# A change to a kernel

A Trainium2 kernel in raw Bass. Each change is traced through the code before it is run; then its result is given, and at the end why.

## The inputs

From the reference program:

~~~python
D_MODEL = 1024
BATCH = 1
SEQ = 512
DEPTH = 1
HG_HEADS = 8
HG_DK = 128
HG_DV = D_MODEL // HG_HEADS
HG_KW = HG_HEADS * HG_DK
HG_VW = HG_HEADS * HG_DV
CHUNK = 64
CV_WIDTH = D_MODEL
CV_GROUPS = 8
CONV_K = 3
PROJ_WIDTHS = (HG_KW, HG_KW, HG_VW, HG_VW, CV_WIDTH, CV_WIDTH, CV_WIDTH, D_MODEL, D_MODEL)
PROJ_W = sum(PROJ_WIDTHS)
SPLIT_IDX = tuple(int(v) for v in np.cumsum(PROJ_WIDTHS)[:-1])
N_KEYS = 128
N_EXPERTS = N_KEYS * N_KEYS
PK_HEADS = 8
PK_DKEY = 256
PK_HALF = PK_DKEY // 2
PK_TOPK = 16
PEER_BLOCK = 128
PLE_DIM = 256
LN_EPS = 1e-5
RMS_EPS = 1e-6
ALPHA = (2.0 * DEPTH) ** 0.25
BETA = (8.0 * DEPTH) ** -0.25
kernel_name = "hybrid_hgrn2_shortconv_peer_deepnorm"
_drawn_inputs = setup_inputs
def setup_inputs(seed: int = 0) -> dict:
    key = jax.random.key(seed)
    ks = jax.random.split(key, 20)
    f32 = jnp.float32
    nrm = lambda k, shape, s: jax.random.normal(k, shape, f32) * s
    return {
        "x": nrm(ks[0], (BATCH, SEQ, D_MODEL), 1.0),
        "p": nrm(ks[1], (DEPTH, BATCH, SEQ, PLE_DIM), 1.0),
        "w_in": nrm(ks[2], (DEPTH, D_MODEL, PROJ_W), D_MODEL ** -0.5),
        "lb_param": nrm(ks[3], (DEPTH + 1, HG_KW), 0.5),
        "hg_norm_g": 1.0 + nrm(ks[4], (DEPTH, HG_VW), 0.02),
        "conv_w": nrm(ks[5], (DEPTH, CONV_K, CV_WIDTH), CONV_K ** -0.5),
        "conv_b": nrm(ks[6], (DEPTH, CV_WIDTH), 0.02),
        "w_branch_a": nrm(ks[7], (DEPTH, HG_VW, D_MODEL), BETA * HG_VW ** -0.5),
        "w_branch_b": nrm(ks[8], (DEPTH, CV_WIDTH, D_MODEL), BETA * CV_WIDTH ** -0.5),
        "w_out": nrm(ks[9], (DEPTH, D_MODEL, D_MODEL), BETA * D_MODEL ** -0.5),
        "ln1_g": 1.0 + nrm(ks[10], (DEPTH, D_MODEL), 0.02),
        "ln1_b": nrm(ks[11], (DEPTH, D_MODEL), 0.02),
        "pk_w_q": nrm(ks[12], (DEPTH, D_MODEL, PK_HEADS * PK_DKEY), D_MODEL ** -0.5),
        "pk_sub_keys": nrm(ks[13], (DEPTH, PK_HEADS, 2, N_KEYS, PK_HALF), PK_HALF ** -0.5),
        "pk_u": nrm(ks[14], (DEPTH, N_EXPERTS, D_MODEL), D_MODEL ** -0.5),
        "pk_v": nrm(ks[15], (DEPTH, N_EXPERTS, D_MODEL), BETA),
        "ln2_g": 1.0 + nrm(ks[16], (DEPTH, D_MODEL), 0.02),
        "ln2_b": nrm(ks[17], (DEPTH, D_MODEL), 0.02),
        "ple_w_gate": nrm(ks[18], (DEPTH, D_MODEL, D_MODEL), D_MODEL ** -0.5),
        "ple_w_proj": nrm(ks[19], (DEPTH, PLE_DIM, D_MODEL), PLE_DIM ** -0.5),
    }
def setup_inputs(seed=0):
    import zlib
    import numpy as np
    out = dict(_drawn_inputs(seed))
    spreads = {}
    factors = {'hg_norm_g': 5.348, 'conv_b': 4.018, 'ln2_g': 3.176, 'ln2_b': 3.194}
    for name, (base, spread) in spreads.items():
        noise = np.random.default_rng([zlib.crc32(name.encode()), seed]).standard_normal(out[name].shape)
        drawn = base * np.exp(spread * noise) if base else spread * noise
        out[name] = __import__('jax').numpy.asarray(drawn.astype(out[name].dtype))
    for name, factor in factors.items():
        out[name] = (out[name] * factor).astype(out[name].dtype)
    return out
~~~

## The kernel

This version passes the check below. Parts that the changes do not touch are left out, as marked.

~~~python
from contextlib import ExitStack
import concourse.bass as bass
import numpy as np
from concourse import mybir
P = 128
F32 = mybir.dt.float32
F32R = mybir.dt.float32r
U32 = mybir.dt.uint32
ALU = mybir.AluOpType
ACT = mybir.ActivationFunctionType
AX_X = mybir.AxisListType.X
CW = 2 * P
def build(nc, x, x_t, p_t, w_a, w_in, vec_cols, w_branch_a, w_branch_b, w_out,
          ln1_g, ln1_b, pk_w_q, sub_keys_t, pk_uv, ln2_g, ln2_b, ple_w_gate, ple_w_proj, out):
    SEQ, D = x.shape[1], x.shape[2]
    TB = SEQ // P
    KT = D // P
    HEADS = 8
    CH = 64
    PKH = sub_keys_t.shape[1] // 2
    NK = sub_keys_t.shape[2]
    TOPK = 16
    ALPHA = 2.0 ** 0.25
    LN_EPS, RMS_EPS = 1e-5, 1e-6
    PLE = p_t.shape[2] * P
    UV, DR = 6, 4
    ITEMS = TB * PKH
    BLOCK_ROWS = TOPK * PKH
# ... lines 29 to 32 left out
    with ctx:
        K = 1024
        at = nc.sbuf_base + (-nc.sbuf_base) % 64
# ... lines 36 to 49 left out
        oT = place("oT", [KT, SEQ], F32, o_mix)
# ... lines 51 to 60 left out
        Z_SLOT = (6, 0, 2)
        def slot(i):
            if i < 4:
# ... lines 64 to 69 stand in the diff
        w_lo = place("w_lo", [2, KT, P], F32R, o_w + 8 * K)
        def scratch(name, shape, offset, dt=F32):
            return place(name, shape, dt, offset)
# ... lines 73 to 128 left out
        scores = place("scores", [2, PKH, SEQ], F32, o_xt)
# ... lines 130 to 132 left out
        qhT = [small("qhT0", [2, P]), place("qhT1", [2, SEQ - P], F32, o_mix + 16 * K)]
# ... lines 134 to 142 left out
        x1T0 = ycT[:, :, 0:P]
# ... lines 144 to 148 left out
        w_ple = place("w_ple", [PLE // P, D], F32, o_raw + 16 * K)
# ... lines 150 to 175 left out
        B = [psum[:, i, :] for i in range(8)]
        x_cur = psum[:, 2:4, :].rearrange("p a d -> p (a d)")
        def sem(name):
            return ctx.enter_context(nc.semaphore(name))
        x_in = [sem(f"x_in{b}") for b in range(TB)]
        zh_done, zl_done, zk_done = sem("zh_done"), sem("zl_done"), sem("zk_done")
        xT_in = sem("xT_in")
# ... lines 183 to 189 stand in the diff
        xt_in = [sem(f"xt_in{i}") for i in range(len(X_PARTS))]
        xh_done, xl_done = sem("xh_done"), sem("xl_done")
        hi_done, lo_done, unit_done = sem("hi_done"), sem("lo_done"), sem("unit_done")
# ... lines 193 to 207 left out
        t_done = sem("t_done")
# ... lines 209 to 223 left out
        gate_in, ple_in, ln2_in, p_in = sem("gate_in"), sem("ple_in"), sem("ln2_in"), sem("p_in")
# ... lines 225 to 233 left out
        TK0_DIFF = 21
        STEPS = 15
        def search_rows(i):
# ... lines 237 to 244 stand in the diff
        QUERY0_ROW = {4: 0, 5: 4, 6: 14, 7: 24}
# ... lines 246 to 270 stand in the diff
        SHARED = [r for r in range(ROWS) if shared(r)]
        SHARED_LAG = 1
        JOBS_FIRST = OUT_ROW[-1]
        ACC_ROW = [BLOCK_ROWS * b + t for b, t in enumerate((BLOCK_ROWS - 2, 118, 44, 44))]
        def shared_to(b):
            return len([q for q in SHARED if q < BLOCK_ROWS * (b + 1)])
        def v_count(r):
            return min(r + 1, ROWS - 1) - len([q for q in SHARED if q <= r])
        def v_reader(r):
            if r in SHARED:
# ... lines 281 to 287 stand in the diff
            for r in range(ROWS):
                if r == MERGE_R:
                    last[MERGE_UV] = r - ROWS
                if r == BLOCK_ROWS:
                    del last[MERGE_UV]
                if r == QUERY_R:
                    for n, i in enumerate(QUERY_UV):
# ... lines 295 to 301 left out
            return uv[UV_SLOT[r]]
        def row_loaded(r):
# ... lines 304 to 312 stand in the diff
        C_ROW = [2 * BLOCK_ROWS + 46 + 2 * n for n in range(4 * KT)]
        X1_ROW = BLOCK_ROWS * (TB - 1) + 36
# ... lines 315 to 334 left out
        LOADS = [(("a", hp, j), j) for hp in range(HEADS // 2) for j in range(4)]
        LOADS += [(("z", m, i), Z_SLOT[m % 3] + i) for m in range(len(Z_PARTS)) for i in range(2)]
        LOADS += [(("branch0", n, i), (0, 2, 8, 10)[n] + i) for n in range(4) for i in range(2)]
        LOADS += [(("out0", 0, i), 4 + i) for i in range(2)]
# ... lines 339 to 354 stand in the diff
            BANK.append(bk)
        for m in range(len(Z_PARTS)):
            if m == 5:
                use(3, "ut", 0)
                use(6, "cbt", 0)
            if m == 7:
                use(7, "ut", 1)
            if m == 8:
                use(4, "cbt", 1)
            use(Z_BANK[m], "z", m)
        use(5, "branch0", 0)
        use(6, "branch0", 1)
        use(7, "branch0", 2)
        use(4, "branch0", 3)
        for kh in range(2):
            use(5 + kh, "mixt", kh)
        use(7, "out0", 0)
        use(4, "out0", 1)
        UNIT_BANK = (0, 1, 4, 5)
        use(UNIT_BANK[0], "unit", 0)
        for kh in range(2):
            use(2 + kh, "turn", 0, 0, kh)
        for h in range(4):
            if h == 1:
                use(UNIT_BANK[1], "unit", 1)
            for i in range(4):
                use(2 + i % 2 if h == 0 and i >= 2 else 6 + i % 2, "query", 0, h, i)
        for r in range(UNIT_END[-1] + 1):
            for h in range(4, PKH):
                for i in range(4):
                    if r == QUERY0_ROW[h] + 2 * (i // 2):
                        use(6 + i % 2, "query", 0, h, i)
# ... lines 387 to 400 stand in the diff
                return Z_PARTS[u[1]][0] == CC
            if u[0] == "unit":
                return UNITS[u[1]][0] in (CC, CB)
            if u[0] == "query":
                return u[1:3] == (0, 0) and u[3] >= 2
            return u[0] in ("ut", "cbt", "branch0", "mixt", "out0", "merge", "out")
        def bank(r):
            return BANK[r]
        def t_reader(r):
            vector = by_vector_engine(USES[r])
            n = len([u for u in USES[:r + 1] if by_vector_engine(u) == vector])
            return (t_dve if vector else t_act), n
# ... lines 413 to 421 left out
        def z_read(n):
            m, kq = divmod(n, ZQ)
            return (t_done, USE[TILES[m]] + 1) if kq == ZQ - 1 else (zk_done, (ZQ - 1) * m + kq + 1)
        def last_in(bk):
            return max(r for r in range(len(USES)) if bank(r) == bk)
        def chunk_end(m):
# ... lines 428 to 433 stand in the diff
                src = w_a[j, bass.ds(hp, 1)].rearrange("a p h k n -> p (a h) k n")
                sp.dma_start(raw_a[:, j], src).then_inc(raw_in[j], 16)
# ... lines 436 to 442 left out
            for j in range(4):
                sp.dma_start(raw_a[:, j, 1], w_a[j, 0, :, 1]).then_inc(raw_in[j], 16)
# ... lines 445 to 449 left out
            def fetch(src, *name):
                sp.dma_start(slot(SLOT[name]), src).then_inc(raw_in[SLOT[name]], 16)
# ... lines 452 to 472 left out
            def unit_fetch(n):
                sect, c = UNITS[2 * n]
                fetch(w_in[sect - CB, c // 2], "unit", n)
            sp.wait_ge(t_done, USE["branch0", 0] + 1)
            unit_fetch(0)
            unit_fetch(1)
# ... lines 479 to 481 left out
            for i, g in enumerate((ln1_g, ln1_b)):
                sp.dma_start(ln1[i], g[0].partition_broadcast(P).rearrange("p (k t) -> p k t", t=P)).then_inc(ln1_in, 16)
            sp.wait_ge(zl_done, ZQ * (ZT + 3))
            fetch(pk_w_q[0], "query", 0, 0)
            fetch(pk_w_q[1], "query", 0, 1)
# ... lines 487 to 499 stand in the diff
            def first_parts(n):
                if n < TB:
# ... lines 502 to 534 stand in the diff
                sp.wait_ge(x3_done, b + 1)
# ... lines 536 to 549 stand in the diff
            query_fetch(4)
            query_fetch(5)
            query_fetch(6)
            store(0)
            load_p(1)
            query_fetch(7)
# ... lines 556 to 559 left out
            for i, (d0, d1) in enumerate(LAST_PARTS):
# ... lines 561 to 564 left out
        def _(pool):
# ... lines 566 to 581 left out
            for r in range(ROWS):
# ... lines 583 to 587 left out
                if r == MERGE_R:
                    pool.wait_ge(t_done, USE["merge", 1, 3, 3] + 1)
                elif r == QUERY_R:
                    pool.wait_ge(t_done, USE["query", 1, PKH - 1, 1] + 1)
# ... lines 592 to 596 left out
        def _(act):
            def hi(n, s, kind_slot, half, loads):
                if isinstance(n, int) and n < 4:
                    act.wait_ge(first_in[kind_slot], 16)
                else:
                    act.wait_ge(raw_in[kind_slot], 16 * loads)
# ... lines 603 to 672 left out
            def zh(n):
                m, kq = divmod(n, ZQ)
                if kq == 0:
                    for i in range(2):
                        act.wait_ge(*loaded(*TILES[m], i))
# ... lines 678 to 687 left out
            def z_out(m):
# ... lines 689 to 694 left out
                elif sect == CHH:
                    if q > 0:
                        act.wait_ge(*t_reader(USE["z", 1]))
# ... lines 698 to 702 left out
                nc.scalar.activation(dst, B[bank(r)][:], f).then_inc(t_act, 1)
# ... lines 704 to 707 left out
            for k in range(KT):
                act.wait_ge(xt_in[[b > k for a, b in X_PARTS].index(True)], 16)
# ... lines 710 to 750 left out
            def yc_high(q):
                act.wait_ge(*t_reader(USE["cbt", q]))
# ... lines 753 to 758 left out
            def unit_out(n):
                sect, c = UNITS[n]
                r = USE["unit", n]
                act.wait_ge(t_done, r + 1)
                src = B[bank(r)][:, 0:SEQ - P]
# ... lines 764 to 771 left out
            def turn_out(pc, b):
                for kh in range(2):
                    r = USE["turn", pc, b, kh]
                    act.wait_ge(t_done, r + 1)
# ... lines 776 to 788 stand in the diff
                    r = USE["turn", 0, 0, k // 4]
                    if k % 4 == 0:
                        act.wait_ge(t_done, r + 1)
                    nc.scalar.activation(x1T0[:, k, :], B[bank(r)][:, k % 4 * P:k % 4 * P + P], ACT.Identity,
# ... lines 793 to 801 left out
            def x_current(b):
                if b == 0:
                    act.wait_ge(x1_done, 1)
                    for bk in (2, 3):
                        act.wait_ge(*t_reader(last_in(bk)))
                else:
                    act.wait_ge(dot_done, BLOCK_ROWS * b)
# ... lines 809 to 831 left out
            def tail_row(r):
                for h in range(4, PKH):
                    if r == QUERY0_ROW[h] + 1:
                        query_out(0, h, [0, 1])
                    if r == QUERY0_ROW[h] + 3:
                        query_out(0, h, [2, 3])
                for n in range(len(UNITS)):
                    if n >= EARLY and r == UNIT_END[n] + (1 if UNITS[n][0] == CHH else 3) and not by_vector_engine(("unit", n)):
                        unit_out(n)
                for b in range(1, TB):
                    if r == NORM_ROW[b] + 1:
# ... lines 843 to 854 stand in the diff
                    nc.scalar.activation(x2T[:, 4 * kh:4 * kh + 4, :].rearrange("p k t -> p (k t)"), B[6 + kh][:],
                                         ACT.Copy).then_inc(x2T_done, 1)
            def c_copy(n):
                act.wait_ge(c_mm, n + 1)
                if n == 0:
                    act.wait_ge(t_done, USE["query", 1, PKH - 1, 1] + 1)
# ... lines 861 to 887 left out
            query_out(0, 1)
            exps_of(0)
            x_current(0)
            query_out(0, 2)
            query_out(0, 3)
            for r in range(ROWS):
                row(r)
                if r % BLOCK_ROWS == BLOCK_ROWS - 1 and r < ROWS - 1:
                    x_current(r // BLOCK_ROWS + 1)
                for i, rows in SEARCH:
                    if r == rows[9] + (i > 1):
                        exps_of(i)
                tail_row(r)
                b, k = divmod(r - BLOCK_ROWS, BLOCK_ROWS)
# ... lines 902 to 910 stand in the diff
                    c_copy(C_ROW.index(r) // KT)
                if r in HI_ROW:
                    gate_hi(HI_ROW.index(r))
# ... lines 914 to 918 left out
            for i, (d0, d1) in enumerate(LAST_PARTS):
# ... lines 920 to 924 left out
        def _(dve):
# ... lines 926 to 1032 left out
            def u_of(q):
                r = USE["z", 3 * q + 1]
                dve.wait_ge(t_done, r + 1)
                dve.wait_ge(*t_reader(USE["z", 3 * q]))
                if q > 0:
                    dve.wait_ge(t_done, USE["ut", 0] + 1)
                V.tensor_tensor(u_tok[:], B[bank(r)][:], ch_tok[:], ALU.mult).then_inc(t_dve, 1)
# ... lines 1040 to 1060 left out
            def gate_conv0(q):
                r = USE["cbt", q]
                dve.wait_ge(t_done, r + 1)
                dve.wait_ge(*t_reader(USE["ut", q]))
                y = ycT[:, 4 * q:4 * q + 4, 0:P]
                V.tensor_tensor(y, y, B[bank(r)][:].rearrange("p (k t) -> p k t", t=P), ALU.mult).then_inc(t_dve, 1)
            def mix0(n):
# ... lines 1068 to 1071 left out
                dve.wait_ge(*t_reader(USE["z", 6 + n]))
                if ab == 0:
                    V.tensor_tensor(mix_tok[:, d], ga_tok[:, d], B[bank(r)][:], ALU.mult).then_inc(t_dve, 1)
                else:
                    V.tensor_tensor(gb_tok[:, d], gb_tok[:, d], B[bank(r)][:], ALU.mult).then_inc(t_dve, 1)
                    dve.wait_ge(*t_reader(r))
# ... lines 1078 to 1120 left out
            def conv_in(n):
# ... lines 1122 to 1125 left out
                dve.wait_ge(*t_reader(USE["unit", n - 2]))
                V.tensor_tensor(u[:, 2:], u[:, 2:], B[bank(r)][:, 0:SEQ - P], ALU.mult).then_inc(t_dve, 1)
                dve.wait_ge(*t_reader(r))
# ... lines 1129 to 1136 left out
            def conv_out(n):
# ... lines 1138 to 1141 left out
                V.tensor_tensor(ycT[:, c, P:], ycT[:, c, P:], B[bank(r)][:, 0:SEQ - P], ALU.mult).then_inc(t_dve, 1)
            def merge(pc, c, i):
                bs = blocks(pc)
# ... lines 1145 to 1149 left out
                if i == 0 and c == 0:
                    dve.wait_ge(*t_reader(USE["unit", len(UNITS) - 1]))
                V.scalar_tensor_tensor(out=g, in0=g, scalar=1.0, in1=B[bank(r)][:, 0:n],
                                       op0=ALU.add, op1=ALU.mult).then_inc(t_dve, 1)
                if i >= 2:
                    k = 2 * c + i - 2
                    dve.wait_ge(*t_reader(r))
                    V.tensor_tensor(gaT[:, k, t], gaT[:, k, t], gbT[:, k, t], ALU.add).then_inc(merged, 1)
            def residual(pc, c, b):
                r = USE["out", pc, c, b]
                if c == 0:
                    dve.wait_ge(x_in[b], 16)
                dve.wait_ge(t_done, r + 1)
                xs = x_of(b)[:, c * CW:(c + 1) * CW]
                V.scalar_tensor_tensor(out=xs, in0=xs, scalar=2.0 * ALPHA, in1=B[bank(r)][:, 0:CW],
                                       op0=ALU.mult, op1=ALU.add).then_inc(t_dve, 1)
# ... lines 1166 to 1186 left out
            def norm1_stats(b):
                dve.wait_ge(*t_reader(USE["out", 1, 3, b]))
# ... lines 1189 to 1191 left out
            def stats0(q):
                dve.wait_ge(*t_reader(USE["out0", q]))
# ... lines 1194 to 1204 left out
            def gained0():
                dve.wait_ge(ln1_in, 32)
                dve.wait_ge(t_done, USE["turn", 0, 0, 1] + 1)
# ... lines 1208 to 1220 left out
            def search(i, k):
                base = TK * (i - 1)
                s = i % 2
# ... lines 1224 to 1230 stand in the diff
                    for a in range(2):
                        dve.wait_ge(tk, base + 1 + a)
                        V.max_index(best_i[:, a, 0:8], best[:, a, 0:8], sc[:, a]).then_inc(tk, 1)
# ... lines 1234 to 1292 left out
            def search_first():
# ... lines 1294 to 1300 left out
                for a in range(2):
                    dve.wait_ge(t_done, USE["query", 0, 0, 2 + a] + 1)
# ... lines 1303 to 1333 left out
                for a in range(2):
                    dve.wait_ge(*t_reader(USE["query", 0, 0, 2 + a]))
# ... lines 1336 to 1355 left out
            def dot(r):
                if r % BLOCK_ROWS == 0:
                    dve.wait_ge(x1_cur, 2 * (r // BLOCK_ROWS) + 2)
# ... lines 1359 to 1372 left out
            def fin_sum(b):
                if b > 0:
                    dve.wait_ge(stored, 16 * b)
                for i in range(2):
# ... lines 1377 to 1379 left out
                    else:
                        dve.wait_ge(v_used, v_count(BLOCK_ROWS * (b + 1) - 1))
# ... lines 1382 to 1472 left out
            def tail_row(r):
                for n, (sect, c) in enumerate(UNITS):
# ... lines 1475 to 1480 left out
                    if sect == CB and r == UNIT_END[n] + 2:
                        conv_out(n)
# ... lines 1483 to 1491 stand in the diff
                    if r == NORM_ROW[b] + 1:
                        norm1_scale(b)
                    if r == NORM_ROW[b] + 2:
# ... lines 1495 to 1521 left out
            for r in range(ROWS):
# ... lines 1523 to 1534 left out
                for i, rows in SEARCH:
                    for k2 in range(STEPS):
                        if rows[k2] == r:
                            search(i, k2)
# ... lines 1539 to 1547 stand in the diff
                if r - 1 in HI_ROW:
                    gate_lo(HI_ROW.index(r - 1))
# ... lines 1550 to 1559 left out
        def _(pe):
            T = nc.tensor
# ... lines 1562 to 1576 left out
            def unit(n, s, bk):
# ... lines 1578 to 1585 left out
            def turn(g, s):
# ... lines 1587 to 1623 left out
            def mean_square(g):
# ... lines 1625 to 1627 left out
                T.matmul(B[4][:], ones[:], sq_lo[:], start=False, stop=True).then_inc(rms_done, 1)
# ... lines 1629 to 1658 left out
            def t_free(r):
                before = [q for q in range(r) if bank(q) == bank(r)]
                pe.wait_ge(*(t_reader(before[-1]) if before else AFTER_HEADS[bank(r)]))
# ... lines 1662 to 1680 left out
            def pair0(r, name, lhs):
                t_free(r)
                for i in range(2):
                    pe.wait_ge(*loaded(*name, i))
# ... lines 1685 to 1717 left out
            def unit_mm(n, k):
                r = USE["unit", n]
                if k == 0:
                    if n == 0:
                        pe.wait_ge(xT_in, 16)
                    pe.wait_ge(*loaded("unit", n // 2))
# ... lines 1724 to 1729 left out
            def merge(pc, c, i, ks=range(KT)):
                bs = blocks(pc)
# ... lines 1732 to 1736 left out
                for k in ks:
                    if k == 0:
                        pe.wait_ge(*loaded("merge", 2 * c + ab))
                        if c == 0 and i == 2:
                            pe.wait_ge(*t_reader(USE["unit", UNITS.index((CB, KT - 1))]))
# ... lines 1742 to 1746 left out
            def out_chunk(pc, c, b, ks=range(KT)):
                w = slot(SLOT["out", c])
                r = USE["out", pc, c, b]
                for k in ks:
                    if k == 0:
                        pe.wait_ge(*loaded("out", c))
                        pe.wait_ge(merged, KT)
                        t_free(r)
                    last = T.matmul(B[bank(r)][:, 0:CW], gaT[:, k, b * P:(b + 1) * P], w[:, k, :],
                                    start=(k == 0), stop=(k == KT - 1), skip_group_check=True)
                    if k == KT - 1:
                        last.then_inc(t_done, 1)
            def turn_x(pc, b):
                if b > 0:
                    pe.wait_ge(x1_done, b + 1)
                for kh in range(2):
                    if b == 0:
                        pe.wait_ge(x1n_done, kh + 1)
                    r = USE["turn", pc, b, kh]
                    t_free(r)
                    for k in range(4):
                        last = T.transpose(B[bank(r)][:, k * P:(k + 1) * P],
# ... lines 1769 to 1785 stand in the diff
                    last = T.matmul(B[bank(r)][:, 0:n], w[:, k, a * P:a * P + P], turned[:, k, :],
                                    start=(k == 0), stop=(k == KT - 1), skip_group_check=True)
# ... lines 1788 to 1794 stand in the diff
                    r = USE["query", pc, h, 2 + a]
# ... lines 1796 to 1802 stand in the diff
            def sum_v(r):
                b, k = divmod(r, BLOCK_ROWS)
                last_of_block = k == BLOCK_ROWS - 1 or r == ROWS - 2
                if r in FIRST and b > 0:
                    pe.wait_ge(acc_out, 2 * b)
                if r in FIRST and b == 0:
                    for bk in range(2):
                        pe.wait_ge(*t_reader(last_in(bk)))
# ... lines 1811 to 1813 left out
                for i in range(2):
                    last = T.matmul(B[i][:], diag[:, n % DR, :], row_uv(r)[:, D + i * 512:D + (i + 1) * 512],
# ... lines 1816 to 1824 left out
            def x2_turn(b):
                for kh in range(2):
# ... lines 1827 to 1832 left out
                    if b == 0:
                        pe.wait_ge(*t_reader(last_in(6 + kh)))
# ... lines 1835 to 1853 left out
            def gate_mm(b, n):
                i, k = divmod(n, KT)
                if n == 0:
                    pe.wait_ge(x2T_done, 2 * b + 2)
                    if b == 0:
                        pe.wait_ge(gate_in, 16)
                last = T.matmul(B[6 + i][:], x2T[:, k, :], w_gate[:, k, i * 512:(i + 1) * 512],
                                start=(k == 0), stop=(k == KT - 1), skip_group_check=True)
                if k == KT - 1:
                    last.then_inc(g_mm, 1)
            def proj_mm(b, n):
                i, k = divmod(n, PLE // P)
                if n == 0:
                    pe.wait_ge(p_in, 16 * b + 16)
                    if b == 0:
                        pe.wait_ge(ple_in, 16)
                if k == 0 and b < TB - 1:
                    pe.wait_ge(g_sig, 2 * b + i + 1)
                if k == 0 and b == TB - 1:
                    pe.wait_ge(*t_reader(last_in(4 + i)))
                last = T.matmul(B[P_BANK[b == TB - 1] + i][:], pT[:, k, :], w_ple[:, k, i * 512:(i + 1) * 512],
                                start=(k == 0), stop=(k == PLE // P - 1), skip_group_check=True)
                if k == PLE // P - 1:
                    last.then_inc(p_mm, 1)
            def tail_row(r):
                for h in range(4, PKH):
                    if r == QUERY0_ROW[h]:
                        query(0, h, 0)
                        query(0, h, 1)
                    if r == QUERY0_ROW[h] + 2:
                        score(0, h)
                for n in range(len(UNITS)):
                    for i in range(UNIT_MM):
                        if r == UNIT_ROW[n][i]:
                            unit_mm(n, i)
                for n, t in enumerate(MERGE_ROW):
                    if r == t:
# ... lines 1891 to 1907 stand in the diff
            intra(HEADS - 1)
            z_tile(2)
# ... lines 1910 to 1913 left out
            turn_tok(u_tok, t_reader(USE["z", 1]), "ut", 0)
            turn_tok(cb_tok, t_reader(USE["z", 2]), "cbt", 0)
            z_tile(5)
            z_tile(6)
            turn_tok(u_tok, t_reader(USE["z", 4]), "ut", 1)
            z_tile(7)
            turn_tok(cb_tok, t_reader(USE["z", 5]), "cbt", 1)
# ... lines 1921 to 1936 left out
            for h in range(4):
# ... lines 1938 to 1940 left out
                if h == 0:
                    for i in range(5, UNIT_MM):
                        unit_mm(1, i)
                    unit_mm(EARLY, 0)
            for r in range(ROWS):
# ... lines 1946 to 1951 left out
                if r in ACC_ROW:
                    add_acc(ACC_ROW.index(r))
                if r > JOBS_FIRST:
# ... lines 1955 to 1966 stand in the diff
                    for n in range(4):
                        proj_mm(TB - 1, n)
# ... lines 1969 to 1971 left out
            for i, (d0, d1) in enumerate(LAST_PARTS):
                for part in range(2):
                    for k in range(KT):
# ... lines 1975 to 1978 left out
                        for xx, w in (((x2T_hi, wg_hi), (x2T_hi, wg_lo)), ((x2T_lo, wg_hi),))[part]:
                            last = T.matmul(B[LAST_BANK[i]][:, 0:d1 - d0], xx[:, k, :], w[:, k, d0:d1],
# ... lines 1981 to 2029 left out
~~~

## The check

Each version is built for the chip and then run in the instruction-level simulator with its race detector on. The run must end, and the outputs must be finite and agree with the reference within bounds. A version can fail by a data race, a semaphore race, a deadlock, NaN or inf, wrong values, a read of memory that it has not written, or a refusal by the build. The simulator fills memory that was never written with NaN and refuses most reads of bytes that still belong to an earlier tile.

## Change 1, to the kernel above

~~~diff
--- before.py
+++ after.py
@@ -64,6 +64,8 @@
                 return raw[:, i]
             if i < 6:
                 return raw_w[:, i - 4]
+            if i == 12:
+                return scores[:, 0, :, 2 * P:]
             return raw_y[:, i - 6] if i < 8 else raw_g[:, i - 8]
         raw_a = place("raw_a", [4, 2, KT, P], F32, o_raw)
         w_hi = place("w_hi", [2, KT, P], F32R, o_w)
@@ -183,7 +185,7 @@
         yc0_step, yc0_done, mix_step = sem("yc0_step"), sem("yc0_done"), sem("mix_step")
         vecs_in = sem("vecs_in")
         first_in = [sem(f"first_in{j}") for j in range(4)]
-        raw_in = [sem(f"raw_in{i}") for i in range(12)]
+        raw_in = [sem(f"raw_in{i}") for i in range(13)]
         consts = sem("consts")
         lb_step = sem("lb_step")
         X_PARTS = [(0, 1), (1, 2), (2, 4), (4, 6), (6, 8)]
@@ -237,8 +239,12 @@
             if i == 1:
                 return [k // 3 for k in range(STEPS)]
             if i == PKH:
-                return [SCORE_ROW[0] + 2 + k // 2 for k in range(STEPS)]
+                return [SCORE_ROW[1, 0] + 2 + k // 2 for k in range(STEPS)]
+            if i == PKH + SPLIT:
+                return [SCORE_ROW[1, SPLIT] + 2 + k // 2 for k in range(STEPS)]
             return [TOPK * (i - 2) + TOPK // 2 + k for k in range(STEPS)]
+        SPLIT = 2
+        MERGE0 = 68
         UNITS = [(sect, 2 * cp + i) for cp in range(KT // 2) for sect in (6, 5, 4) for i in range(2)]
         UNITS += [(sect, 2 * cp + i) for sect in (7, 8) for cp in range(KT // 2) for i in range(2)]
         UNIT_MM = KT
@@ -246,25 +252,28 @@
         X_UNIT = 12
         EARLY = 2
         UNIT_ROW = [[-1] * UNIT_MM] * EARLY
-        UNIT_ROW += [[(UNIT_MM * n + i) * 58 // (UNIT_MM * (len(UNITS) - EARLY)) for i in range(UNIT_MM)]
+        UNIT_ROW += [[(UNIT_MM * n + i) * MERGE0 // (UNIT_MM * (len(UNITS) - EARLY)) for i in range(UNIT_MM)]
                      for n in range(len(UNITS) - EARLY)]
         UNIT_ROW[EARLY] = [-1] + UNIT_ROW[EARLY][1:]
         UNIT_END = [rows[-1] for rows in UNIT_ROW]
-        MERGE_ROW = [58 + n * 23 // 128 for n in range(16 * KT)]
-        OUT_ROW = [83 + n * 11 // 96 for n in range(4 * (TB - 1) * KT)]
-        NORM_ROW = [None] + [OUT_ROW[-1] + 1 + 2 * b for b in range(1, TB)]
+        MERGE_ROW = [MERGE0 + n * 25 // 128 for n in range(16 * KT)]
+        OUT0 = MERGE_ROW[-1] + 2
+        OUTS = [(c, 1) for c in range(4)] + [(c, b) for c in range(4) for b in range(2, TB)]
+        OUT_ROW = [OUT0 + n * 5 // 32 for n in range(4 * KT)]
+        OUT_ROW += [OUT0 + 5 + n * 14 // 64 for n in range(4 * (TB - 2) * KT)]
+        NORM_ROW = [None, OUT0 + 7] + [OUT_ROW[-1] + 3 + 2 * b for b in range(TB - 2)]
         TURN_ROW = [None] + [NORM_ROW[b] + 3 for b in range(1, TB)]
-        Q0 = TURN_ROW[-1] + 2
-        QUERY_ROW = [[Q0 + (n * 5 // 16 if h == 0 else 6 + n * 6 // 16 if h == 1 else 17 + 14 * (h - 2) + n * 9 // 16)
-                      for n in range(2 * KT)] for h in range(PKH)]
-        SCORE_ROW = [QUERY_ROW[h][-1] + 2 for h in range(PKH)]
+        LATER = [(1, h) for h in range(SPLIT)] + [(2, h) for h in range(SPLIT)] + [(1, h) for h in range(SPLIT, PKH)]
+        QUERY0 = {(1, 0): (TURN_ROW[1] + 2, 3), (1, 1): (TURN_ROW[1] + 7, 3), (2, 0): (TURN_ROW[3] + 2, 4),
+                  (2, 1): (TURN_ROW[3] + 8, 4), (1, 2): (TURN_ROW[3] + 14, 6), (1, 3): (TURN_ROW[3] + 22, 7)}
+        QUERY0.update({(1, h): (123 + 14 * (h - 2), 9) for h in range(4, PKH)})
+        QUERY_ROW = {q: [QUERY0[q][0] + n * QUERY0[q][1] // 16 for n in range(2 * KT)] for q in LATER}
+        SCORE_ROW = {q: QUERY_ROW[q][-1] + 2 for q in LATER}
         SEARCH = [(i, search_rows(i)) for i in range(1, ITEMS)]
         def shared(r):
             b, k = divmod(r, BLOCK_ROWS)
             if b == 0:
-                if r <= OUT_ROW[-1] + 3:
-                    return True
-                return r % 3 == 1 and 106 <= r <= 120
+                return r <= OUT_ROW[-1]
             if b == 1:
                 return k % 2 == 0 if 4 <= k <= 30 else 30 < k <= 104 and k % 3 == 1
             return k % 4 == 0 and 4 <= k <= 30
@@ -281,7 +290,7 @@
                 return acc_step, SHARED.index(r) + 1
             return v_used, v_count(r)
         MERGE_UV, QUERY_UV = 6, (7, 8)
-        MERGE_R, QUERY_R = BLOCK_ROWS - 2 - 5 * (UV + 1), QUERY_ROW[-1][-1] + 11
+        MERGE_R, QUERY_R = BLOCK_ROWS - 2 - 3 * (UV + 1), QUERY_ROW[1, PKH - 1][-1] + 11
         def uv_slots():
             last = {i: i - UV for i in range(UV)}
             slots = []
@@ -304,9 +313,9 @@
             return row_in[UV_SLOT[r]], 16 * UV_SLOT[:r + 1].count(UV_SLOT[r])
         def row_previous(r):
             return max((q for q in range(r) if UV_SLOT[q] == UV_SLOT[r]), default=None)
-        FIN_TURN = 5
-        FIN_GATE = [8 + n for n in range(2 * KT)]
-        FIN_P = [FIN_GATE[-1] + 2 + n for n in range(4)]
+        FIN_TURN = [21] + [5] * (TB - 1)
+        FIN_GATE = [[t + 3 + n for n in range(2 * KT)] for t in FIN_TURN]
+        FIN_P = [[rows[-1] + 2 + n for n in range(4)] for rows in FIN_GATE]
         P_BANK = (6, 4)
         LAST_PARTS = [(0, 512), (512, 768), (768, 1024)]
         LAST_BANK = (2, 3, 0)
@@ -339,16 +348,24 @@
         LOADS += [(("unit", n), n) for n in range(2)]
         LOADS += [(("out0", 1, i), 2 + i) for i in range(2)]
         LOADS += [(("query", 0, h), (4, 5, 2)[h % 3]) for h in range(PKH)]
-        LOADS += [(("unit", n), n - 2 if n < 4 else (n - 2) % 3) for n in range(2, len(UNITS) // 2)]
-        LOADS += [(("merge", m), m % 3) for m in range(8)]
-        LOADS += [(("out", c), (c + 2) % 3) for c in range(4)]
-        LOADS += [(("query", 1, h), h % 2) for h in range(PKH)]
+        RING = (0, 1, 2, 12)
+        LOADS += [(("unit", n), 12 if n == 2 else RING[(n - 3) % 4]) for n in range(2, len(UNITS) // 2)]
+        LOADS += [(("merge", m), RING[(m + 1) % 4]) for m in range(8)]
+        LOADS += [(("out", c), RING[(c + 1) % 4]) for c in range(4)]
+        LOADS += [(("query", 1, h), (1, 2, 0)[h] if h < 3 else h % 2) for h in range(PKH)]
         SLOT = dict(LOADS)
         def loaded(*name):
             names = [n for n, slot in LOADS if slot == SLOT[name]]
             return raw_in[SLOT[name]], 16 * (names.index(name) + 1)
         def blocks(pc):
             return range(*PIECES[pc])
+        def asked(pc, h):
+            if pc == 1:
+                return range(1, 2 if h < SPLIT else TB)
+            return range(0, 1) if pc == 0 else range(2, TB)
+        def asked_with(i):
+            b, h = divmod(i, PKH)
+            return 0 if b == 0 else 2 if b > 1 and h < SPLIT else 1
         USES, BANK = [], []
         def use(bk, *name):
             USES.append(name)
@@ -387,14 +404,23 @@
             for n in range(len(UNITS)):
                 if r == UNIT_END[n]:
                     use(UNIT_BANK[n % 4], "unit", n)
-        rest = [("merge", 1, c, i) for c in range(4) for i in range(4)]
-        rest += [("out", 1, c, b) for c in range(4) for b in blocks(1)]
-        rest += [("turn", 1, b, kh) for b in blocks(1) for kh in range(2)]
-        for n, name in enumerate(rest):
-            use(4 + (n + 2) % 4, *name)
-        for h in range(PKH):
-            for i in range(4):
-                use(4 + i % 2, "query", 1, h, i)
+        for n in range(16):
+            use(4 + (n + 2) % 4, "merge", 1, n // 4, n % 4)
+        for r in range(OUT_ROW[0], SCORE_ROW[1, PKH - 1] + 1):
+            for n, (c, b) in enumerate(OUTS):
+                if r == OUT_ROW[KT * n + KT - 1]:
+                    use(4 + (n + 2) % 4 if b == 1 else (0, 1, 6, 7)[n % 4], "out", 1, c, b)
+            for b in range(1, TB):
+                if r == TURN_ROW[b]:
+                    for kh in range(2):
+                        use((4 if b == 1 else 6) + kh, "turn", 1, b, kh)
+            for q in LATER:
+                for a in range(2):
+                    if r == QUERY_ROW[q][KT * a + KT - 1]:
+                        use(4 + a, "query", *q, a)
+                if r == SCORE_ROW[q]:
+                    for a in range(2):
+                        use(4 + a, "query", *q, 2 + a)
         USE = {name: n for n, name in enumerate(USES)}
         def by_vector_engine(u):
             if u[0] == "z":
@@ -428,6 +454,8 @@
             if m < 8:
                 return USE["merge", 1, m // 2, 2 * (m % 2) + 1] + 1
             return USE["out", 1, m - 8, TB - 1] + 1
+        def query_end(pc, h):
+            return USE["query", pc, h, 1] + 1
         @block.sync
         def _(sp):
             def load(j, hp):
@@ -487,13 +515,14 @@
             sp.wait_ge(zl_done, ZQ * (ZT + 4))
             sp.dma_start(keysT[:], sub_keys_t).then_inc(keys_in, 16)
             fetch(pk_w_q[2], "query", 0, 2)
-            sp.wait_ge(t_done, USE["unit", 1] + 1)
             unit_fetch(2)
             for h in (3, 4, 5):
                 sp.wait_ge(t_done, USE["query", 0, h - 3, 1] + 1)
                 fetch(pk_w_q[h], "query", 0, h)
+            sp.wait_ge(t_done, USE["unit", 1] + 1)
+            unit_fetch(3)
             sp.wait_ge(t_done, USE["unit", 3] + 1)
-            unit_fetch(3)
+            unit_fetch(4)
             for h in (6, 7):
                 sp.wait_ge(t_done, USE["query", 0, h - 3, 1] + 1)
                 fetch(pk_w_q[h], "query", 0, h)
@@ -502,33 +531,31 @@
                     sp.dma_start(x_of(n), xf[:, n, :]).then_inc(x_in[n], 16)
                 else:
                     sp.dma_start(ln2_gain[:], ln2_g[0].partition_broadcast(P)).then_inc(ln2_in, 16)
-            for n in range(4, len(UNITS) // 2):
-                if n == 4:
+            for n in range(5, len(UNITS) // 2):
+                if n == 5:
                     sp.wait_ge(t_done, USE["query", 0, 5, 1] + 1)
-                elif n < 7:
-                    sp.wait_ge(t_done, USE["unit", 2 * (n - 3) + 1] + 1)
                 else:
-                    sp.wait_ge(t_done, USE["unit", 2 * (n - 3) + 1] + 1)
+                    sp.wait_ge(t_done, USE["unit", 2 * (n - 4) + 1] + 1)
                 unit_fetch(n)
                 if n == X_UNIT:
                     sp.wait_ge(t_done, USE["query", 0, PKH - 1, 1] + 1)
                 if X_UNIT <= n < X_UNIT + TB:
                     first_parts(n - X_UNIT + 1)
             def tail_fetch(m, src, *name):
-                if m < 3:
-                    sp.wait_ge(t_done, USE["unit", len(UNITS) - 5 + 2 * m] + 1)
+                if m < 4:
+                    sp.wait_ge(t_done, USE["unit", len(UNITS) - 7 + 2 * m] + 1)
                 else:
-                    sp.wait_ge(t_done, chunk_end(m - 3))
+                    sp.wait_ge(t_done, chunk_end(m - 4))
                 fetch(src, *name)
             for m in range(8):
                 tail_fetch(m, (w_branch_a, w_branch_b)[m % 2][m // 2], "merge", m)
             for c in range(4):
                 tail_fetch(8 + c, w_out[c], "out", c)
             def query_fetch(h):
-                if h < 2:
-                    sp.wait_ge(t_done, chunk_end(9 + h))
+                if h < 3:
+                    sp.wait_ge(t_done, chunk_end((8, 9, 11)[h]))
                 else:
-                    sp.wait_ge(t_done, USE["query", 1, h - 2, 1] + 1)
+                    sp.wait_ge(t_done, query_end(2, 0) if h == 3 else query_end(1, h - 2))
                 fetch(pk_w_q[h], "query", 1, h)
             ov = out.rearrange("a (b p) d -> p (a b) d", p=P)
             def store(b):
@@ -536,14 +563,12 @@
                 sp.dma_start(ov[:, b, :], x2[:]).then_inc(stored, 16)
             def load_p(b):
                 sp.dma_start(pT[:], p_t[b]).then_inc(p_in, 16)
-            query_fetch(0)
-            query_fetch(1)
-            sp.wait_ge(t_done, chunk_end(11))
-            sp.dma_start(w_ple[:], ple_w_proj).then_inc(ple_in, 16)
+            for h in range(4):
+                query_fetch(h)
             sp.wait_ge(x1_done, TB)
             sp.dma_start(w_gate[:], ple_w_gate).then_inc(gate_in, 16)
-            query_fetch(2)
-            query_fetch(3)
+            sp.wait_ge(t_done, query_end(2, 1))
+            sp.dma_start(w_ple[:], ple_w_proj).then_inc(ple_in, 16)
             load_p(0)
             sp.wait_ge(acc_out, 2)
             sp.dma_start(ln2_bias[:], ln2_b[0].partition_broadcast(P)).then_inc(ln2_in, 16)
@@ -776,13 +801,14 @@
                     dst = oT[:, 4 * kh:4 * kh + 4, b * P:(b + 1) * P]
                     nc.scalar.activation(dst, B[bank(r)][:].rearrange("p (k t) -> p k t", t=P), ACT.Copy).then_inc(t_act, 1)
             def query_out(pc, h, parts=range(4)):
-                bs = blocks(pc)
+                bs = asked(pc, h)
                 n = P * len(bs)
+                at = P * (bs[0] - 1) if pc > 0 else 0
                 for i in parts:
                     r = USE["query", pc, h, i]
                     act.wait_ge(t_done, r + 1)
                     src = B[bank(r)][:, 0:n]
-                    o = qhT[pc][:, i, 0:n] if i < 2 else scores[:, i - 2, h, bs[0] * P:bs[0] * P + n]
+                    o = qhT[pc > 0][:, i, at:at + n] if i < 2 else scores[:, i - 2, h, bs[0] * P:bs[0] * P + n]
                     nc.scalar.activation(o, src, ACT.Copy).then_inc(t_act, 1)
             def turn_out0():
                 for k in range(KT):
@@ -843,12 +869,12 @@
                         root_of(b, ln_var, ln_root, True)
                     if r == TURN_ROW[b] + 1:
                         turn_out(1, b)
-                for h in range(PKH):
+                for q in LATER:
                     for a in range(2):
-                        if r == QUERY_ROW[h][KT * a + KT - 1] + 1:
-                            query_out(1, h, [a])
-                    if r == SCORE_ROW[h] + 1:
-                        query_out(1, h, [2, 3])
+                        if r == QUERY_ROW[q][KT * a + KT - 1] + 1:
+                            query_out(*q, [a])
+                    if r == SCORE_ROW[q] + 1:
+                        query_out(*q, [2, 3])
             def x2_turn_out(b):
                 for kh in range(2):
                     act.wait_ge(x2_tr, 2 * b + kh + 1)
@@ -902,9 +928,9 @@
                 if b >= 0:
                     if k == 2:
                         root_of(b, x2_var, x2_root)
-                    if k == FIN_TURN + 1:
+                    if k == FIN_TURN[b] + 1:
                         x2_turn_out(b)
-                    if k == FIN_GATE[-1] + 1:
+                    if k == FIN_GATE[b][-1] + 1:
                         gate_tanh(b, 0)
                         gate_tanh(b, 1)
                 if r in C_ROW and C_ROW.index(r) % KT == KT - 1:
@@ -1224,7 +1250,7 @@
                 b, h = divmod(i, PKH)
                 sc = scores[:, :, h, b * P:(b + 1) * P]
                 if k == 0:
-                    dve.wait_ge(*t_reader(USE["query", min(i // PKH, 1), i % PKH, 3]))
+                    dve.wait_ge(*t_reader(USE["query", asked_with(i), i % PKH, 3]))
                     for a in range(2):
                         V.max(best[:, a, 0:8], sc[:, a]).then_inc(tk, 1)
                 if k == 1:
@@ -1483,9 +1509,9 @@
                 for n in range(16):
                     if r == MERGE_ROW[KT * n + KT - 1] + 3:
                         merge(1, n // 4, n % 4)
-                for n in range(4 * (TB - 1)):
+                for n, (c, b) in enumerate(OUTS):
                     if r == OUT_ROW[KT * n + KT - 1] + 3:
-                        residual(1, n // (TB - 1), 1 + n % (TB - 1))
+                        residual(1, c, b)
                 for b in range(1, TB):
                     if r == NORM_ROW[b]:
                         norm1_stats(b)
@@ -1539,9 +1565,9 @@
                 tail_row(r)
                 if b >= 0:
                     for i in range(2):
-                        if k == FIN_P[2 * i + 1] + 1:
+                        if k == FIN_P[b][2 * i + 1] + 1:
                             fin_gate(b, i)
-                    if k == FIN_P[3] + 2:
+                    if k == FIN_P[b][3] + 2:
                         fin_add(b)
                 if r == X1_ROW:
                     add_x1()
@@ -1769,17 +1795,17 @@
                                            x_of(b)[:, (4 * kh + k) * P:(4 * kh + k + 1) * P], ident[:])
                     last.then_inc(t_done, 1)
             def query(pc, h, a, ks=range(KT)):
-                bs = blocks(pc)
-                t = slice(bs[0] * P, (bs[-1] + 1) * P)
+                bs = asked(pc, h)
                 n = P * len(bs)
-                w = slot(SLOT["query", pc, h])
-                turned = x1T0 if pc == 0 else oT[:, :, P:]
+                name = ("query", min(pc, 1), h)
+                w = slot(SLOT[name])
+                turned = x1T0 if pc == 0 else oT[:, :, bs[0] * P:(bs[-1] + 1) * P]
                 r = USE["query", pc, h, a]
                 for k in ks:
                     if k == 0:
-                        pe.wait_ge(*loaded("query", pc, h))
+                        pe.wait_ge(*loaded(*name))
                         if h == 0 and pc > 0:
-                            pe.wait_ge(*t_reader(USE["turn", pc, bs[-1], 1]))
+                            pe.wait_ge(*t_reader(USE["turn", 1, bs[-1], 1]))
                         t_free(r)
                     if (pc, h, a) == (0, 0, 0):
                         pe.wait_ge(*(t_reader(USE["turn", 0, 0, k // 4]) if k % 4 == 3 else (x1T_step, k - k // 4 + 1)))
@@ -1788,7 +1814,8 @@
                     if k == KT - 1:
                         last.then_inc(t_done, 1)
             def score(pc, h):
-                bs = blocks(pc)
+                bs = asked(pc, h)
+                at = bs[0] - 1 if pc > 0 else 0
                 if pc == 0 and h == 0:
                     pe.wait_ge(keys_in, 16)
                 for a in range(2):
@@ -1796,7 +1823,7 @@
                     t_free(r)
                     pe.wait_ge(*t_reader(USE["query", pc, h, a]))
                     for i in range(len(bs)):
-                        last = T.matmul(B[bank(r)][:, i * P:(i + 1) * P], qhT[pc][:, a, i * P:(i + 1) * P],
+                        last = T.matmul(B[bank(r)][:, i * P:(i + 1) * P], qhT[pc > 0][:, a, (at + i) * P:(at + i + 1) * P],
                                         keysT[:, 2 * h + a, :], start=True, stop=True, skip_group_check=True)
                     last.then_inc(t_done, 1)
             FIRST = [min(r for r in range(BLOCK_ROWS * b, BLOCK_ROWS * (b + 1)) if r not in SHARED) for b in range(TB)]
@@ -1891,17 +1918,16 @@
                         merge(1, n // (4 * KT), n // KT % 4, [n % KT])
                 for n, t in enumerate(OUT_ROW):
                     if r == t:
-                        m = n // KT
-                        out_chunk(1, m // (TB - 1), 1 + m % (TB - 1), [n % KT])
+                        out_chunk(1, *OUTS[n // KT], [n % KT])
                 for b in range(1, TB):
                     if r == TURN_ROW[b]:
                         turn_x(1, b)
-                for h in range(PKH):
-                    for n, t in enumerate(QUERY_ROW[h]):
+                for q in LATER:
+                    for n, t in enumerate(QUERY_ROW[q]):
                         if r == t:
-                            query(1, h, n // KT, [n % KT])
-                    if r == SCORE_ROW[h]:
-                        score(1, h)
+                            query(*q, n // KT, [n % KT])
+                    if r == SCORE_ROW[q]:
+                        score(*q)
             z_tile(0)
             turn(HEADS - 1, 1)
             z_tile(1)
@@ -1955,12 +1981,12 @@
                     tail_row(r)
                 b, k = divmod(r - BLOCK_ROWS, BLOCK_ROWS)
                 if b >= 0:
-                    if k == FIN_TURN:
+                    if k == FIN_TURN[b]:
                         x2_turn(b)
-                    if k in FIN_GATE:
-                        gate_mm(b, FIN_GATE.index(k))
-                    if k in FIN_P:
-                        proj_mm(b, FIN_P.index(k))
+                    if k in FIN_GATE[b]:
+                        gate_mm(b, FIN_GATE[b].index(k))
+                    if k in FIN_P[b]:
+                        proj_mm(b, FIN_P[b].index(k))
                 if r in C_ROW:
                     c_matmul(C_ROW.index(r))
                 if r == ROWS - 8:
~~~

### Trace

1. Hunks in order.
 - `slot(12)` becomes `scores[:, 0, :, 2 * P:]`; `raw_in` grows to 13.
 - `search_rows`, `MERGE0`, `UNIT_ROW`, `MERGE_ROW`, `OUTS`, `OUT_ROW`, `NORM_ROW`, `LATER`, `QUERY_ROW`, `SCORE_ROW`, `shared` give a new schedule.
 - `MERGE_R`, `QUERY_R`, and per-block `FIN_TURN`, `FIN_GATE`, `FIN_P`.
 - `LOADS` uses `RING = (0, 1, 2, 12)`; `asked` and `asked_with` are new.
 - `USES` is rebuilt: outs on banks 4-7, then 0, 1, 6, 7; turns on 4/5 or 6/7; queries on 4/5.
 - SP fetch waits and the `w_ple` load move.
 - ACT, DVE and PE loops follow `LATER`, `OUTS` and the per-block FIN lists.

2. Rows by hand. `UNITS` has 40 entries, so the last unit row is 303*68//304 = 67. Merges occupy 68..92. `OUT0` = 94; block 1 outs end at 98, the others at 112. `NORM_ROW` = 101, 115, 117; `TURN_ROW` = 104, 118, 120. Queries: (1,0) 106..108, score 110; (1,1) 111..113, score 115; (2,0) 122..125, score 127; (2,1) 128..131, score 133; (1,2) 134..139, score 141; (1,3) 142..148, score 150; (1,7) ends at 201, score 203.

3. Slot 12 shape and count. The view is [P, 8, 256] F32, the shape of a weight chunk [KT, CW]. Its users are unit pairs 2, 6, 10, 14, 18, then merge 2, merge 6, out 2: eight loads, indices 0..12 within 13 semaphores, in `LOADS` order and fetch order alike.

4. Is a ring slot overwritten before its reader ends? Pair 3 (slot 0) waits `USE["unit", 1]`; pair 4 (slot 1) waits unit 3; pair 5 (slot 2) waits query (0,5); pair 6 (slot 12) waits 2*(6-4)+1 = unit 5, the last reader of pair 2; pair 19 waits unit 31, the end of pair 15. Merge m < 4 waits unit 33+2m: 33, 35, 37, 39, the ends of pairs 16..19. Merge 4 waits `chunk_end(0)`; out 3 waits `chunk_end(7)`. Each matches the previous tenant.

5. Slots after the outs. Query 0 enters slot 1 after `chunk_end(8)`, query 1 enters slot 2 after `chunk_end(9)`, query 2 enters slot 0 after `chunk_end(11)`. Query 3 enters slot 1, whose weights are read by both (1,0) and (2,0); `query_end(2, 0)` covers the later. `w_ple` sits at `o_raw + 16 * K`, slot 2; `query_end(2, 1)` covers its last reader. Queries 4..7 alternate slots 0 and 1 behind `query_end(1, h - 2)`.

6. Does slot 12 meet score data? Before the outs finish, `query_out` writes tokens 0..127 for pc 0 and 128..255 for (1,0) and (1,1). Tokens 256 and up are first written for (2,0), after `act.wait_ge(t_done, r + 1)` on a score that follows the last out in PE order. The Trainium skill's TensorE page says matmuls complete in program order, so out 2's weights have been consumed.

7. Does the early fetch into slot 12 hit an older tenant of `o_xt`? The pair 2 fetch now follows `zl_done >= ZQ * (ZT + 4)`, and SP already waited for branch0 0, which PE issues after every z tile. The buffers placed at `o_xt` and the home of the reloaded xT are in left-out lines. This stays a risk, not a finding.

8. Do `USES` and PE order agree? In `tail_row` PE runs outs, turns, then each `q`'s matmuls and score; the list loop has the same nesting. No out, turn and query end out of that order: 98, 104, 107, 108, 110, 112.. interleave by row in both. At row 112 the last out precedes the end of (1,1) a=0 in both lists.

9. Do reader counts agree? ACT drains turns, queries and scores all one row later, in the same nesting: 105, 108, 109, 111, 113, 114, 116, 119, 121, 124. DVE drains outs at +3 in `OUTS` order, after the merges. Thus `t_act` and `t_dve` counts hold.

10. Are PSUM banks ordered? Out n=4..11 use 0, 1, 6, 7, 0, 1, 6, 7 while turn block 1 and (1,0), (1,1) use 4 and 5. Each goes through `t_free`. `sum_v` starts on banks 0 and 1 at `FIRST[0]` = 113, since rows through 112 are shared; it waits for the readers of outs 8 and 9, drained at rows 110 and 112. `x_cur` keeps banks 2 and 3, which no new use touches. `x2_turn(0)`, now row 149, waits for `last_in(6)` and `last_in(7)`.

11. Can the earlier query race on data? (1,0) reads oT block 1 after `t_reader(turn 1,1,1)`; (2,0) waits for turn 3. Later h rely on those waits. qhT1 offsets are 0..127 for (1,*) with h < 2 and 128..383 for (2,*), equal in `query_out` and `score`. The oT writes at row 105 follow the merges' completion. qhT1 at `o_mix + 16 * K` is now written while outs still read gaT until row 112. The place of gaT is left out, so nothing printed shows an overlap.

12. Norms: the block 1 residual of c=3 runs at DVE row 101 before `norm1_stats(1)` in the same row; blocks 2 and 3 finish residuals at 114 and 115 before stats at 115 and 117.

13. Does any wait close a cycle? PE row 94 waits `merged >= KT`, finished by DVE at row 95. DVE's merge there needs PE row 92 only, and rows through 112 are shared, freed by `acc_step`, so no PE sum is needed. SP's store(0) waits for fin_add(0) at row 128+46 = 174; query 7 is fetched after it and needed at 193. Query 6 is fetched before it, needed at 179. No cycle.

14. Searches: item 7 runs 88..102, item 8 112..119, item 9 120..134, item 10 143..150, item 11 152..166. Scores precede each. Item 16 waits (2,0), item 18 waits (1,2), from `asked_with`. `MERGE_R` = 105 comes after merge row 92, and slot 6 is used at 105, 112, 119, 126, as the seven-slot cycle intends. FIN gate rows 152..167 and projections 169..172 stay inside block 1.

15. Weighing: slots, banks, counters and rows close by lines printed. The riskiest new access is the pair 2 DMA into `scores[:, 0, :, 2 * P:]`, ordered behind the z tiles by the branch0 `t_done` wait; the other is the earlier qhT1 write. Both depend partly on unseen placement. The forecast is that the version passes.

Verdict before the run: it passes the check (chance of passing: 74 in 100).

### Result

The version passed the check. It also gave the right result on a Trainium2 chip.

## Why change 1 passed

A near version deadlocked:

~~~text
DeadlockException: Deadlock detected!
simulate(): machine quiescent with 37 timeline(s) still parked — deadlock:
  core 0 I-12705: parked on SemWait { wait: SyncWait { sync_type: semaphore, id: 180, ant_name: Some("t_act"), wait_mode: sem_ge_imm, wait_value: Some(66), wait_reg: None }, receive_overhead_ns: 29 }
  core 0 I-3594: parked on SemWait { wait: SyncWait { sync_type: semaphore, id: 178, ant_name: Some("t_done"), wait_mode: sem_ge_imm, wait_value: Some(120), wait_reg: None }, receive_overhead_ns: 8 }
[cut]
~~~

From that version to this one:

~~~diff
--- before.py
+++ after.py
@@ -414,5 +414,5 @@
                 if r == TURN_ROW[b]:
                     for kh in range(2):
-                        use(6 + kh, "turn", 1, b, kh)
+                        use((4 if b == 1 else 6) + kh, "turn", 1, b, kh)
             for q in LATER:
                 for a in range(2):
~~~

The fragile place is the bank of the block 1 turn. `USES` records an out at the row of its last matmul, but PE calls `t_free(r)` at its first. Out 7 of `OUTS` starts at row 99 + 24*14//64 = 104 and ends at row 105, so it is recorded after the turn of row 104. In `tail_row` PE runs the out matmuls before `turn_x`.

In the near version, `use(6 + kh, "turn", 1, b, kh)` puts the turn's second half on bank 7, which is also out 7's bank. `t_free` of out 7 then waits for ACT to drain a turn that PE issues later in the same row, and ACT waits for that turn. The message shows one timeline parked on `t_act` 66 and another on `t_done` 120. These are likely PE and ACT, as the text does not name the instructions.

`use((4 if b == 1 else 6) + kh, "turn", 1, b, kh)` moves this turn to banks 4 and 5, whose last outs are 2 and 3, ended by row 98. Out 7's predecessor on bank 7 is then out 1, already issued. The next tenants, the two halves of query (1,0), start at rows 106 and 107. The turns of rows 118 and 120 can use banks 6 and 7 because the outs end at row 112. The rule comes from the code.

The trace in hindsight. The forecast was right, but the deciding point was not tested. Step 8 compared only the rows where groups end, and step 10 closed the banks with "Each goes through `t_free`", although that wait is what hangs in the near version. Neither asked whether a group that starts at row 104 and ends at row 105 waits on a use recorded between. Step 13 looked for cycles in `merged`, the SP fetches and the store only.

One detail of step 6 is false: the scores of (1,1) are written after the outs finish, since that score is at row 115 and the last out ends at row 112; its conclusion about tokens 256 and up still holds. Steps 7 and 11 rested on left-out placements at `o_xt` and of gaT, and step 14's slot 6 rows on left-out lines of `uv_slots`. The simulator pass and the right chip result show no failure from them. Step 15 named two other accesses as riskiest.

To carry over. When a schedule records a bank's use at a group's last matmul but waits at its first, check for each group spread over rows that no use of the same bank is recorded between those rows and issued after the first matmul on the same engine.
